# Padded and offset SBUF layouts for split weights and activations, a shared scratch tag for the rsqrt helper, and a regrouped matmul order in the second feed-forward block

A Trainium2 kernel in Tile, reviewed for correctness before it was run.

## The reference

~~~python
import math
import jax, jax.numpy as jnp
from jax import lax
import numpy as np
D_MODEL = 2048
BATCH = 1
SEQ = 256
DEPTH = 1
N_HEADS = 8
HEAD_DIM = 64
ATTN_W = N_HEADS * 2 * HEAD_DIM
Q_BLOCK = 128
CONV_CH = 1024
CONV_WIDTH = 31
NUM_BUCKETS = 32
MAX_DISTANCE = 128
D_FF = 5632
N_IN = 3 * ATTN_W + 2 * CONV_CH + 2 * D_MODEL
NEG_INF = -1e30
kernel_name = "hybrid_diffattn_conformer_conv_gated"
def rms_norm(x, g, eps=1e-6):
    xf = x.astype(jnp.float32)
    y = xf * lax.rsqrt(jnp.mean(xf * xf, axis=-1, keepdims=True) + eps)
    return (y * g.astype(jnp.float32)).astype(x.dtype)
def layer_norm(x, g, b, eps=1e-5):
    xf = x.astype(jnp.float32)
    mu = jnp.mean(xf, axis=-1, keepdims=True)
    var = jnp.mean(jnp.square(xf - mu), axis=-1, keepdims=True)
    y = (xf - mu) * lax.rsqrt(var + eps)
    return (y * g.astype(jnp.float32) + b.astype(jnp.float32)).astype(x.dtype)
def swiglu(h, w_gate, w_up, w_down):
    return (jax.nn.silu(h @ w_gate) * (h @ w_up)) @ w_down
def t5_bucket(n):
    max_exact = NUM_BUCKETS // 2
    nf = jnp.maximum(n, 1).astype(jnp.float32)
    large = max_exact + (jnp.log(nf / max_exact) / math.log(MAX_DISTANCE / max_exact)
                         * (NUM_BUCKETS - max_exact)).astype(jnp.int32)
    large = jnp.minimum(large, NUM_BUCKETS - 1)
    return jnp.where(n < max_exact, n, large)
def diff_attention(q1, q2, k1, k2, v, lam, rel_bias_table):
    B, H, S, dh = q1.shape
    dv = v.shape[-1]
    nb = S // Q_BLOCK
    scale = dh ** -0.5
    kpos = jnp.arange(S, dtype=jnp.int32)
    def to_blocks(t):
        return t.reshape(B, H, nb, Q_BLOCK, dh).transpose(2, 0, 1, 3, 4)
    def one_block(args):
        qb1, qb2, start = args
        qpos = start + jnp.arange(Q_BLOCK, dtype=jnp.int32)
        rel = qpos[:, None] - kpos[None, :]
        causal = rel >= 0
        bias = jnp.transpose(rel_bias_table[t5_bucket(jnp.maximum(rel, 0))],
                             (2, 0, 1)).astype(jnp.float32)
        def probs(qb, k):
            s = jnp.einsum('bhqd,bhkd->bhqk', qb, k).astype(jnp.float32) * scale + bias
            s = jnp.where(causal, s, NEG_INF)
            return jax.nn.softmax(s, axis=-1)
        a = probs(qb1, k1) - lam * probs(qb2, k2)
        return jnp.einsum('bhqk,bhkd->bhqd', a.astype(v.dtype), v)
    starts = jnp.arange(nb, dtype=jnp.int32) * Q_BLOCK
    out = lax.map(one_block, (to_blocks(q1), to_blocks(q2), starts))
    return out.transpose(1, 0, 3, 2, 4).reshape(B, S, H, dv)
def causal_depthwise_conv(u, w, b):
    C = u.shape[-1]
    y = lax.conv_general_dilated(
        u, w[:, None, :].astype(u.dtype), window_strides=(1,),
        padding=[(CONV_WIDTH - 1, 0)],
        dimension_numbers=('NWC', 'WIO', 'NWC'),
        feature_group_count=C)
    return y + b
def setup_inputs(seed: int = 0) -> dict:
    key = jax.random.key(seed)
    ks = jax.random.split(key, 32)
    f32 = jnp.float32
    def nrm(k, shape, scale):
        return jax.random.normal(k, shape, f32) * scale
    def gain(k, shape):
        return 1.0 + 0.02 * jax.random.normal(k, shape, f32)
    L, D = DEPTH, D_MODEL
    return {
        "x": nrm(ks[0], (BATCH, SEQ, D), 1.0),
        "ffn1_norm_g": gain(ks[1], (L, D)),
        "ffn1_w_gate": nrm(ks[2], (L, D, D_FF), D ** -0.5),
        "ffn1_w_up": nrm(ks[3], (L, D, D_FF), D ** -0.5),
        "ffn1_w_down": nrm(ks[4], (L, D_FF, D), D_FF ** -0.5),
        "mix_norm_g": gain(ks[5], (L, D)),
        "w_in": nrm(ks[6], (L, D, N_IN), D ** -0.5),
        "rel_bias_table": nrm(ks[7], (NUM_BUCKETS, N_HEADS), 0.5),
        "lambda_q1": nrm(ks[8], (L, HEAD_DIM), 0.1),
        "lambda_k1": nrm(ks[9], (L, HEAD_DIM), 0.1),
        "lambda_q2": nrm(ks[10], (L, HEAD_DIM), 0.1),
        "lambda_k2": nrm(ks[11], (L, HEAD_DIM), 0.1),
        "attn_head_norm_g": gain(ks[12], (L, 2 * HEAD_DIM)),
        "w_attn_branch": nrm(ks[13], (L, ATTN_W, D), ATTN_W ** -0.5),
        "conv_dw_w": nrm(ks[14], (L, CONV_WIDTH, CONV_CH), CONV_WIDTH ** -0.5),
        "conv_dw_b": nrm(ks[15], (L, CONV_CH), 0.02),
        "conv_ln_g": gain(ks[16], (L, CONV_CH)),
        "conv_ln_b": nrm(ks[17], (L, CONV_CH), 0.02),
        "w_conv_branch": nrm(ks[18], (L, CONV_CH, D), CONV_CH ** -0.5),
        "w_out": nrm(ks[19], (L, D, D), D ** -0.5),
        "ffn2_norm_g": gain(ks[20], (L, D)),
        "ffn2_w_gate": nrm(ks[21], (L, D, D_FF), D ** -0.5),
        "ffn2_w_up": nrm(ks[22], (L, D, D_FF), D ** -0.5),
        "ffn2_w_down": nrm(ks[23], (L, D_FF, D), D_FF ** -0.5),
        "final_norm_g": gain(ks[24], (D,)),
    }
def reference(x, ffn1_norm_g, ffn1_w_gate, ffn1_w_up, ffn1_w_down, mix_norm_g, w_in,
              rel_bias_table, lambda_q1, lambda_k1, lambda_q2, lambda_k2, attn_head_norm_g,
              w_attn_branch, conv_dw_w, conv_dw_b, conv_ln_g, conv_ln_b, w_conv_branch,
              w_out, ffn2_norm_g, ffn2_w_gate, ffn2_w_up, ffn2_w_down, final_norm_g):
    B, S, D = x.shape
    splits = np.cumsum([ATTN_W, ATTN_W, ATTN_W, CONV_CH, CONV_CH, D_MODEL]).tolist()
    for l in range(DEPTH):
        lam_init = 0.8 - 0.6 * math.exp(-0.3 * l)
        x = x + 0.5 * swiglu(rms_norm(x, ffn1_norm_g[l]), ffn1_w_gate[l], ffn1_w_up[l], ffn1_w_down[l])
        h = rms_norm(x, mix_norm_g[l])
        z = h @ w_in[l]
        q, k, v, glu_a, glu_b, gate_a, gate_c = jnp.split(z, splits, axis=-1)
        q = q.reshape(B, S, N_HEADS, 2, HEAD_DIM).transpose(3, 0, 2, 1, 4)
        k = k.reshape(B, S, N_HEADS, 2, HEAD_DIM).transpose(3, 0, 2, 1, 4)
        v = v.reshape(B, S, N_HEADS, 2 * HEAD_DIM).transpose(0, 2, 1, 3)
        lq1 = lambda_q1[l].astype(jnp.float32)
        lk1 = lambda_k1[l].astype(jnp.float32)
        lq2 = lambda_q2[l].astype(jnp.float32)
        lk2 = lambda_k2[l].astype(jnp.float32)
        lam = jnp.exp(jnp.sum(lq1 * lk1)) - jnp.exp(jnp.sum(lq2 * lk2)) + lam_init
        o = diff_attention(q[0], q[1], k[0], k[1], v, lam, rel_bias_table)
        o = rms_norm(o, attn_head_norm_g[l], eps=1e-5) * (1.0 - lam_init)
        attn_branch = o.reshape(B, S, ATTN_W) @ w_attn_branch[l]
        u = glu_a * jax.nn.sigmoid(glu_b)
        u = causal_depthwise_conv(u, conv_dw_w[l], conv_dw_b[l])
        u = jax.nn.silu(layer_norm(u, conv_ln_g[l], conv_ln_b[l]))
        conv_branch = u @ w_conv_branch[l]
        merged = jax.nn.sigmoid(gate_a) * attn_branch + jax.nn.sigmoid(gate_c) * conv_branch
        x = x + merged @ w_out[l]
        x = x + 0.5 * swiglu(rms_norm(x, ffn2_norm_g[l]), ffn2_w_gate[l], ffn2_w_up[l], ffn2_w_down[l])
    return rms_norm(x, final_norm_g)
_first_inputs = setup_inputs
def setup_inputs(seed=0):
    import zlib
    import numpy as np
    out = dict(_first_inputs(seed))
    spreads = {}
    factors = {'ffn1_norm_g': 5.607,
     'mix_norm_g': 3.693,
     'lambda_k1': 8.0,
     'lambda_q2': 8.0,
     'attn_head_norm_g': 200.0,
     'conv_dw_b': 14.682,
     'conv_ln_g': 200.0,
     'conv_ln_b': 200.0,
     'ffn2_norm_g': 32.533,
     'final_norm_g': 22.966}
    for name, (base, spread) in spreads.items():
        noise = np.random.default_rng([zlib.crc32(name.encode()), seed]).standard_normal(out[name].shape)
        drawn = base * np.exp(spread * noise) if base else spread * noise
        out[name] = __import__('jax').numpy.asarray(drawn.astype(out[name].dtype))
    for name, factor in factors.items():
        out[name] = (out[name] * factor).astype(out[name].dtype)
    return out
_narrow_inputs = setup_inputs
def setup_inputs(seed=0):
    out = dict(_narrow_inputs(seed))
    wider = {'attn_head_norm_g': 3.34, 'conv_ln_g': 3.51, 'conv_ln_b': 3.57, 'final_norm_g': 3.19}
    for name, times in wider.items():
        mean = out[name].mean()
        out[name] = (mean + times * (out[name] - mean)).astype(out[name].dtype)
    return out
_drawn_inputs = setup_inputs
def setup_inputs(seed=0):
    import zlib
    import numpy as np
    out = dict(_drawn_inputs(seed))
    spreads = {}
    factors = {}
    for name, (base, spread) in spreads.items():
        noise = np.random.default_rng([zlib.crc32(name.encode()), seed]).standard_normal(out[name].shape)
        drawn = base * np.exp(spread * noise) if base else spread * noise
        out[name] = __import__('jax').numpy.asarray(drawn.astype(out[name].dtype))
    for name, factor in factors.items():
        out[name] = (out[name] * factor).astype(out[name].dtype)
    return out
~~~

## The kernel before

This version passed the check below.

~~~python
import math
from contextlib import ExitStack
import concourse.bass as bass
import concourse.tile as tile
from concourse import mybir
from concourse.masks import make_identity
from concourse._compat import with_exitstack
F32 = mybir.dt.float32
F32R = mybir.dt.float32r
AF = mybir.ActivationFunctionType
ALU = mybir.AluOpType
AX = mybir.AxisListType
P = 128
T = 256
D = 2048
FF = 5632
H = 8
DH = 64
CH = 1024
KW = 31
KT = D // P
CK = 512
KU = 4
KH = 2
NEG = -1e30
LAM_INIT = 0.8 - 0.6 * math.exp(-0.3 * 0)
def bucket(n):
    if n < 16:
        return n
    return min(31, 16 + int(math.log(n / 16) / math.log(8) * 16))
def bcast_rows(ap, n):
    return bass.AP(tensor=ap.tensor, offset=ap.offset, ap=[[0, P], [1, n]])
class Weights:
    def __init__(self, nc, pool, units):
        self.nc, self.pool, self.units = nc, pool, units
        self.ahead, self.bufs, self.raw_bufs = 3, 4, 3
        self.raw, self.parts = {}, {}
        self.nl = self.ns = self.i = 0
        self.extra = {}
    def load_to(self, n, pieces=(KU,), after=None):
        while self.nl < min(n, len(self.units)):
            w = self.pool.tile([P, KU, CK], F32, name="w", tag="w", bufs=self.raw_bufs)
            k = 0
            for m in pieces:
                self.nc.sync.dma_start(out=w[:, k:k + m], in_=self.units[self.nl][:, k:k + m])
                k += m
                if after is not None:
                    after(k)
            self.raw[self.nl] = w
            self.nl += 1
    def split_first(self):
        wh = self.pool.tile([P, KH, CK], F32R, name="wh", tag="wh", bufs=self.bufs)
        wl = self.pool.tile([P, KH, CK], F32R, name="wl", tag="wl", bufs=self.bufs)
        for k in range(KH):
            w = self.raw[0][:, k]
            self.nc.scalar.activation(wh[:, k], w, AF.Copy)
            self.nc.vector.tensor_tensor(wl[:, k], w, wh[:, k].bitcast(F32), ALU.subtract)
        self.parts[0] = (wh, wl)
        self.ns = 1
    def split_to(self, n):
        while self.ns < min(n, len(self.units) * KU // KH):
            h = self.ns
            u, k = divmod(h * KH, KU)
            self.load_to(u + 1)
            w = self.raw[u][:, k:k + KH]
            if h in self.extra:
                wh, wl = self.extra[h]
            else:
                wh = self.pool.tile([P, KH, CK], F32R, name="wh", tag="wh", bufs=self.bufs)
                wl = self.pool.tile([P, KH, CK], F32R, name="wl", tag="wl", bufs=self.bufs)
            self.nc.scalar.activation(wh, w, AF.Copy)
            self.nc.vector.tensor_tensor(wl, w, wh.bitcast(F32), ALU.subtract)
            self.parts[h] = (wh, wl)
            self.ns += 1
            if k + KH == KU:
                del self.raw[u]
                self.load_to(u + 1 + self.raw_bufs)
    def next(self, held=0):
        i = self.i
        n = i + 1 + self.ahead - held
        if self.extra and n > min(self.extra) and i <= max(self.extra):
            n = min(n + len(self.extra), max(self.extra) + 1 + self.bufs)
        self.split_to(n)
        self.i += 1
        return self.parts.pop(i)
def units_of(w, r0, nk, c0):
    return [w[c0 // CK, u] for u in range(r0 // KU, (r0 + nk) // KU)]
class Side:
    def __init__(self):
        self.jobs = []
    def add(self, gen, rate, delay=0):
        self.jobs.append([gen, rate, -delay * rate])
    def tick(self, n=1):
        for job in list(self.jobs):
            job[2] += n * job[1]
            while job[2] >= 1:
                job[2] -= 1
                if next(job[0], self) is self:
                    self.jobs.remove(job)
                    break
    def finish(self):
        while self.jobs:
            self.tick()
@with_exitstack
def block_kernel(
    ctx: ExitStack,
    tc: tile.TileContext,
    x, g1, w1g, w1u, w1d, gm, w_in, table, lq1, lk1, lq2, lk2, head_g, w_attn,
    conv_w, conv_b, ln_g, ln_b, w_conv, w_out, g2, w2g, w2u, w2d, final_g, out,
):
    nc = tc.nc
    const = ctx.enter_context(tc.tile_pool(name="const", bufs=1))
    big = ctx.enter_context(tc.tile_pool(name="big", bufs=1))
    wpool = ctx.enter_context(tc.tile_pool(name="wpool", bufs=2))
    work = ctx.enter_context(tc.tile_pool(name="work", bufs=2))
    small = ctx.enter_context(tc.tile_pool(name="small", bufs=3))
    dram = ctx.enter_context(tc.tile_pool(name="dram", bufs=1, space=bass.MemoryType.DRAM))
    psum = ctx.enter_context(tc.tile_pool(name="psum", bufs=5, space=bass.MemoryType.PSUM))
    pmisc = ctx.enter_context(tc.tile_pool(name="pmisc", bufs=3, space=bass.MemoryType.PSUM))
    ctx.enter_context(tc.manual_schedule())
    groups = [[0, 1, 2, 3], [4, 5, 6, 7], [8, 9, 10]]
    def up_units(wg, wu, grp):
        us = []
        for fc in grp:
            us += units_of(wg, 0, KT, fc * CK) + units_of(wu, 0, KT, fc * CK)
        return us
    def down_units(wd, grp):
        us = []
        for dc in range(4):
            us += units_of(wd, grp[0] * 4, len(grp) * 4, dc * CK)
        return us
    in_cols = [4096, 4608, 3072, 3584, 0, 1024, 2048, 512, 1536, 2560]
    in_cols += [5120 + dc * CK for dc in range(8)]
    units = []
    for grp in groups:
        units += up_units(w1g, w1u, grp) + down_units(w1d, grp)
    for c in in_cols:
        units += units_of(w_in, 0, KT, c)
    for w in (w_attn, w_conv):
        for dc in range(4):
            units += units_of(w, 0, 8, dc * CK)
    for dc in range(4):
        units += units_of(w_out, 0, KT, dc * CK)
    for grp in groups[:2]:
        units += up_units(w2g, w2u, grp) + down_units(w2d, grp)
    units += up_units(w2g, w2u, groups[2]) + down_units(w2d, [8, 9])
    last0 = len(units) * KU // KH
    units += down_units(w2d, [10])
    W = Weights(nc, wpool, units)
    g1_sb = const.tile([P, KT], F32, name="g1_sb")
    nc.sync.dma_start(out=g1_sb, in_=g1)
    xT = big.tile([P, KT, T], F32, name="xT")
    def load_x(k0, k1):
        nc.sync.dma_start(out=xT[:, k0:k1], in_=x[:, k0:k1])
    load_x(0, 2)
    W.load_to(1, pieces=(1, 1, 2), after=lambda k: load_x(2, 4) if k == 2 else None)
    for u in range(1, 3):
        load_x(4 * u, 4 * u + 2)
        W.load_to(u + 1, pieces=(2, 2), after=lambda k: load_x(4 * u + 2, 4 * u + 4) if k == 2 else None)
    load_x(12, 16)
    def load_small(src, shape, name):
        t = const.tile(shape, F32, name=name)
        nc.gpsimd.dma_start(out=t, in_=src)
        return t
    warm = small.tile([P, 1], F32, name="warm", bufs=1)
    nc.vector.memset(warm, 1.0)
    nc.scalar.activation(warm, warm, AF.Silu)
    ident = const.tile([P, P], F32, name="ident")
    make_identity(nc, ident)
    ones = const.tile([P, P], F32, name="ones")
    nc.gpsimd.memset(ones, 1.0 / D)
    def region(r, i, shape, dtype, name):
        return big.tile(shape, dtype, name=name, tag=f"{r}{i}")
    def split_halves(r, name):
        return [region(r, i, [P, 8, 2 * T], F32R, f"{name}{i}") for i in range(2)]
    def split_pair(r, name):
        halves = split_halves(r, name)
        return lambda kt: halves[kt // 8][:, kt % 8, :]
    def split_scaled(dst, src, g):
        nc.scalar.activation(dst[:, 0:T], src, AF.Copy, scale=g)
        yield
        nc.vector.scalar_tensor_tensor(dst[:, T:2 * T], src, g, dst[:, 0:T].bitcast(F32), ALU.mult, ALU.subtract)
    def split(dst, src):
        nc.scalar.activation(dst[:, 0:T], src, AF.Copy)
        yield
        nc.vector.tensor_tensor(dst[:, T:2 * T], src, dst[:, 0:T].bitcast(F32), ALU.subtract)
    def tmp():
        return work.tile([P, T], F32, name="t", tag="t", bufs=5)
    def add_square(acc, src, first, square=None):
        dst = acc if first else tmp()
        if square is None:
            nc.scalar.activation(dst, src, AF.Square)
        else:
            square.tensor_tensor(dst, src, src, ALU.mult)
        if not first:
            nc.gpsimd.tensor_tensor(acc, acc, dst, ALU.add)
    def rsqrt(dst, src, scale, eps):
        shape = list(dst.shape)
        v = work.tile(shape, F32, name="rs_v", tag=f"rsv{shape[-1]}", bufs=1)
        t = work.tile(shape, F32, name="rs_t", tag=f"rst{shape[-1]}", bufs=1)
        nc.vector.tensor_scalar(v, src, scale, eps, ALU.mult, ALU.add)
        nc.scalar.activation(dst, v, AF.Sqrt)
        yield
        nc.vector.reciprocal(dst, dst)
        yield
        nc.vector.tensor_tensor(t, dst, dst, ALU.mult)
        nc.vector.tensor_tensor(t, t, v, ALU.mult)
        yield
        nc.vector.tensor_scalar(t, t, -0.5, 1.5, ALU.mult, ALU.add)
        nc.vector.tensor_tensor(dst, dst, t, ALU.mult)
        yield
    def mean_d(acc):
        ps = pmisc.tile([P, CK], F32, name="ps_mean", tag="misc")
        nc.tensor.matmul(ps[:, 0:T], lhsT=ones, rhs=acc, start=True, stop=True)
        return ps[:, 0:T]
    def norm_tiles(name):
        acc = work.tile([P, T], F32, name=f"acc_{name}", tag="acc", bufs=1)
        rstd = work.tile([P, T], F32, name=f"rstd_{name}", tag="rstd", bufs=2)
        return acc, rstd
    def rstd_steps(acc, rstd, n, eps):
        yield from rsqrt(rstd, mean_d(acc), D / n, eps)
    side = Side()
    flows = []
    def tick(n=1):
        for f in list(flows):
            if next(f, flows) is flows:
                flows.remove(f)
        side.tick(n)
    def lin(nk, xs, evac, before=None):
        ps = [psum.tile([P, CK], F32, name="ps_mm", tag="mm") for _ in range(4)]
        us = [[u] for u in range(nk // KH - 2)] + [[nk // KH - 2, nk // KH - 1]]
        for pair in us:
            parts = []
            for u in pair:
                if before is not None:
                    before(u)
                parts.append(W.next(held=len(parts)))
            def high(ct, i):
                kt = pair[0] * KH + i
                w = parts[i // KH][0][:, i % KH, ct * P:(ct + 1) * P]
                nc.tensor.matmul(ps[ct], lhsT=w, rhs=xs(kt), start=(kt == 0), stop=(kt == nk - 1))
            def low(ct, i):
                kt = pair[0] * KH + i
                w = parts[i // KH][1][:, i % KH, ct * P:(ct + 1) * P]
                nc.tensor.matmul(ps[ct][:, T:2 * T], lhsT=w, rhs=xs(kt)[:, 0:T], start=False, stop=False)
            if before is not None and pair == [0]:
                for i in range(KH):
                    for ct in range(4):
                        high(ct, i)
                for ct in range(4):
                    for i in range(KH):
                        low(ct, i)
                tick(4)
                continue
            for ct in range(4):
                for i in range(len(pair) * KH):
                    if pair[0] * KH + i < nk - 1:
                        high(ct, i)
                        low(ct, i)
                    else:
                        low(ct, i)
                        high(ct, i)
                if len(pair) > 1:
                    flows.append(evac(ct, ps[ct]))
                tick(len(pair))
    def tok_products(ps, wh, wl, k0, xs, tt, first, last):
        for kk in range(KH):
            X = xs(k0 + kk)
            hi, lo = X[:, tt * P:(tt + 1) * P], X[:, T + tt * P:T + (tt + 1) * P]
            nc.tensor.matmul(ps, lhsT=hi, rhs=wl[:, kk, :], start=(first and kk == 0), stop=False)
            nc.tensor.matmul(ps, lhsT=hi, rhs=wh[:, kk, :], start=False, stop=False)
            nc.tensor.matmul(ps, lhsT=lo, rhs=wh[:, kk, :], start=False, stop=(last and kk == KH - 1))
    def lin_tok(nk, xs, evac):
        ps = [psum.tile([P, CK], F32, name="ps_mm", tag="mm") for _ in range(2)]
        nu = nk // KH
        for u in range(nu):
            wh, wl = W.next()
            for tt in range(2):
                tok_products(ps[tt], wh, wl, u * KH, xs, tt, u == 0, u == nu - 1)
                if u == nu - 1:
                    flows.append(evac(tt, ps[tt]))
                tick(2)
    def halves_sum(dst, ps, scale=1.0):
        r = work.tile([P, T], F32, name="rh", tag="rh", bufs=3)
        nc.scalar.activation(r, ps[:, T:2 * T], AF.Copy, scale=scale)
        if scale == 1.0:
            nc.vector.tensor_tensor(dst, ps[:, 0:T], r, ALU.add)
        else:
            nc.vector.scalar_tensor_tensor(dst, ps[:, 0:T], scale, r, ALU.mult, ALU.add)
    def ffn_up(h, rstd, grp, a, before=None, late=None):
        s_2 = None
        def pair_of(ci, s_t):
            def gate_act(ct):
                s = s_t[:, ct, :]
                nc.vector.tensor_tensor(s, s, rstd, ALU.mult)
                yield
                nc.scalar.activation(s, s, AF.Silu)
                nc.gpsimd.tensor_tensor(s, s, rstd, ALU.mult)
            def gate_evac(ct, ps):
                halves_sum(s_t[:, ct, :], ps)
                if late is None or ci > 0:
                    yield from gate_act(ct)
                else:
                    yield
            def gate_late():
                yield from late
                for ct in range(4):
                    yield from gate_act(ct)
            def up_evac(ct, ps):
                t = tmp()
                halves_sum(t, ps)
                nc.vector.tensor_tensor(t, t, s_t[:, ct, :], ALU.mult)
                yield
                yield from split(a(ci * 4 + ct), t)
            lin(KT, h, gate_evac, before if ci == 0 else None)
            if late is not None and ci == 0:
                side.add(gate_late(), 0.5)
            lin(KT, h, up_evac)
        for ci in range(len(grp)):
            if ci % 2 == 0:
                s_2 = big.tile([P, 2, 4, T], F32, name="s_t", tag="y")
            pair_of(ci, s_2[:, ci % 2])
    def residual_evac(dc, scale, last):
        def evac(ct, ps):
            kt = dc * 4 + ct
            nc.vector.scalar_tensor_tensor(xT[:, kt, :], ps[:, 0:T], scale, xT[:, kt, :], ALU.mult, ALU.add)
            nc.vector.scalar_tensor_tensor(xT[:, kt, :], ps[:, T:2 * T], scale, xT[:, kt, :], ALU.mult, ALU.add)
            if last is not None:
                yield from last(kt)
            yield
        return evac
    def next_norm(h, acc, g):
        def f(kt):
            yield
            add_square(acc, xT[:, kt, :], kt == 0)
            yield from split_scaled(h(kt), xT[:, kt, :], g[:, kt:kt + 1])
        return f
    h1 = split_pair("P", "h1_")
    acc1, rstd1 = norm_tiles("1")
    def split_x(kt):
        fs = [split_scaled(h1(kt + k), xT[:, kt + k, :], g1_sb[:, kt + k:kt + k + 1]) for k in range(2)]
        for f in fs:
            next(f)
        for f in fs:
            next(f, None)
        for k in range(2):
            add_square(acc1, xT[:, kt + k, :], kt + k == 0, square=nc.gpsimd)
    def start(u):
        if u == 0:
            W.ahead = 1
            split_x(0)
            W.split_first()
        if u < 7:
            split_x(2 * u + 2)
        else:
            W.ahead = 3
    loads = {}
    def late_loads():
        for name, src, shape in (
            ("gm", gm, [P, KT]), ("g2", g2, [P, KT]), ("cw", conv_w, [P, 8, KW]), ("cb", conv_b, [P, 8]),
            ("lng", ln_g, [P, 8]), ("lnb", ln_b, [P, 8]), ("gh", bcast_rows(head_g, P), [P, P]),
            ("tab", table, [H, 32]),
        ):
            loads[name] = load_small(src, shape, f"{name}_sb")
            yield
        lam = work.tile([P, 4, DH], F32, name="lam", tag="aw", bufs=1)
        for i, src in enumerate((lq1, lk1, lq2, lk2)):
            nc.gpsimd.dma_start(out=lam[:, i], in_=bcast_rows(src, DH))
            yield
        loads["lam"] = lam
    side.add(late_loads(), 0.2, delay=64)
    row_1 = dram.tile([H, 384], F32, name="row_1")
    row_d = dram.tile([H, P, 385], F32, name="row_d")
    def bias_rows():
        row = work.tile([H, 384], F32, name="bias_row", tag="s2", bufs=1)
        nc.gpsimd.memset(row[:, 256:384], NEG)
        rel = 0
        while rel < 256:
            end = rel
            while end < 256 and bucket(end) == bucket(rel):
                end += 1
            b = bucket(rel)
            nc.gpsimd.tensor_copy(row[:, 256 - end:256 - rel], loads["tab"][:, b:b + 1].broadcast_to([H, end - rel]))
            rel = end
            yield
        nc.gpsimd.dma_start(out=row_1, in_=row)
        yield
        spread = big.tile([P, H, 384], F32, name="spread", tag="sga")
        for h in range(0, H, 2):
            nc.gpsimd.dma_start(out=spread[:, h:h + 2], in_=bass.AP(tensor=row_1.tensor, offset=row_1.offset + h * 384,
                                                                  ap=[[0, P], [1, 2 * 384]]))
            yield
        for h in range(0, H, 2):
            nc.gpsimd.dma_start(out=row_d[h:h + 2, :, 0:384].rearrange("h p c -> p h c"), in_=spread[:, h:h + 2])
            yield
    side.add(bias_rows(), 0.1, delay=256)
    hm = accm = rstdm = None
    for gi, grp in enumerate(groups):
        a = split_pair("Q", "a1_")
        if gi == 0:
            ffn_up(h1, rstd1, grp, a, start, rstd_steps(acc1, rstd1, D, 1e-6))
        else:
            ffn_up(h1, rstd1, grp, a)
        last = None
        if gi == len(groups) - 1:
            hm = split_pair("P", "hm_")
            accm, rstdm = norm_tiles("m")
            last = next_norm(hm, accm, loads["gm"])
        for dc in range(4):
            lin(len(grp) * 4, a, residual_evac(dc, 0.5, last))
    rstd_tok = small.tile([P, 2], F32, name="rstd_tok", bufs=1)
    def token_rstd():
        yield from rstd_steps(accm, rstdm, D, 1e-6)
        ps_rt = pmisc.tile([P, CK], F32, name="ps_rt", tag="misc")
        for _ in range(4):
            yield
        for tt in range(2):
            nc.tensor.matmul(ps_rt[:, tt:tt + 1], lhsT=rstdm[:, tt * P:(tt + 1) * P], rhs=ident[:, 0:1],
                             start=True, stop=True)
        nc.vector.tensor_copy(rstd_tok, ps_rt[:, 0:2])
        yield
    side.add(token_rstd(), 0.5, delay=10)
    neglam = small.tile([P, 1], F32, name="neglam", bufs=1)
    U0 = KW - 1
    u_sb = big.tile([P, 8 * (U0 + T) + 16], F32, name="u_sb")
    u_sb = u_sb[:, 0:8 * (U0 + T)].rearrange("p (c t) -> p c t", c=8)
    y_sb = big.tile([P, 8, T], F32, name="y_sb", tag="y")
    def mixer_setup():
        e12 = small.tile([P, 2], F32, name="e12", bufs=1)
        for j in range(2):
            pr = loads["lam"][:, 2 * j]
            nc.vector.tensor_tensor(pr, pr, loads["lam"][:, 2 * j + 1], ALU.mult)
            nc.vector.tensor_reduce(e12[:, j:j + 1], pr, AX.X, ALU.add)
        nc.scalar.activation(e12, e12, AF.Exp)
        nc.vector.tensor_tensor(neglam, e12[:, 0:1], e12[:, 1:2], ALU.subtract)
        nc.vector.tensor_scalar(neglam, neglam, LAM_INIT, -1.0, ALU.add, ALU.mult)
        nc.vector.tensor_scalar(loads["gh"], loads["gh"], 1.0 - LAM_INIT, None, ALU.mult)
        yield
        nc.gpsimd.memset(u_sb[:, :, 0:U0], 0.0)
        yield
    side.add(mixer_setup(), 1.0, delay=32)
    sb = big.tile([P, 8, T], F32, name="sb", tag="sga")
    def glu_b_evac(c):
        def evac(ct, ps):
            t = tmp()
            halves_sum(t, ps)
            nc.vector.tensor_tensor(t, t, rstdm, ALU.mult)
            yield
            nc.scalar.activation(sb[:, c * 4 + ct, :], t, AF.Sigmoid)
            nc.vector.tensor_tensor(sb[:, c * 4 + ct, :], sb[:, c * 4 + ct, :], rstdm, ALU.mult)
            yield
        return evac
    def glu_a_evac(c):
        def evac(ct, ps):
            t = tmp()
            halves_sum(t, ps)
            nc.vector.tensor_tensor(u_sb[:, c * 4 + ct, U0:U0 + T], t, sb[:, c * 4 + ct, :], ALU.mult)
            yield
        return evac
    attn_done = []
    cT = None
    def conv():
        nonlocal cT
        for b in range(0, 8, 2):
            for j in range(KW):
                for ct in (b, b + 1):
                    w, src, y = loads["cw"][:, ct, j:j + 1], u_sb[:, ct, j:j + T], y_sb[:, ct, :]
                    if j == 0:
                        nc.vector.tensor_scalar(y, src, w, loads["cb"][:, ct:ct + 1], ALU.mult, ALU.add)
                    else:
                        nc.vector.scalar_tensor_tensor(y, src, w, y, ALU.mult, ALU.add)
                    yield
        fold = u_sb[:, :, 0:T]
        def fold_sum(dst, src):
            nc.vector.tensor_tensor(fold[:, 0:4], src[:, 0:4], src[:, 4:8], ALU.add)
            yield
            nc.vector.tensor_tensor(fold[:, 0:2], fold[:, 0:2], fold[:, 2:4], ALU.add)
            yield
            nc.vector.tensor_tensor(dst, fold[:, 0], fold[:, 1], ALU.add)
            for _ in range(4):
                yield
        def each_half(op, row):
            for c in (0, 4):
                nc.vector.tensor_tensor(y_sb[:, c:c + 4], y_sb[:, c:c + 4],
                                        row.unsqueeze(1).broadcast_to([P, 4, T]), op)
                yield
        acc, rs = norm_tiles("c")
        yield from fold_sum(acc, y_sb)
        mu = work.tile([P, T], F32, name="mu", tag=f"rsv{T}", bufs=1)
        nc.scalar.activation(mu, mean_d(acc), AF.Copy, scale=D / CH)
        yield
        yield from each_half(ALU.subtract, mu)
        for c in (0, 4):
            nc.scalar.activation(fold[:, c:c + 4], y_sb[:, c:c + 4], AF.Square)
            yield
        acc2 = work.tile([P, T], F32, name="acc_c2", tag="acc", bufs=1)
        yield from fold_sum(acc2, fold)
        yield from rstd_steps(acc2, rs, CH, 1e-5)
        yield from each_half(ALU.mult, rs)
        for ct in range(8):
            nc.scalar.activation(y_sb[:, ct, :], y_sb[:, ct, :], AF.Silu,
                                 bias=loads["lnb"][:, ct:ct + 1], scale=loads["lng"][:, ct:ct + 1])
            yield
        while not attn_done:
            yield
        cT = region("Q", 1, [P, 8, 2 * T], F32R, "cT")
        for c in (0, 4):
            nc.scalar.activation(cT[:, c:c + 4, 0:T], y_sb[:, c:c + 4], AF.Copy)
            yield
            nc.vector.tensor_tensor(cT[:, c:c + 4, T:2 * T], y_sb[:, c:c + 4], cT[:, c:c + 4, 0:T].bitcast(F32),
                                    ALU.subtract)
            yield
        yield from gate_sigmoid(1)
    lin(KT, hm, glu_b_evac(0))
    lin(KT, hm, glu_b_evac(1))
    lin(KT, hm, glu_a_evac(0))
    lin(KT, hm, glu_a_evac(1))
    side.add(conv(), 0.62, delay=4)
    qk = region("Q", 0, [P, 2, H, T], F32, "qk")
    vo = region("Q", 1, [P, 2, 2, CH], F32, "vo")
    v_sb, o_sb = vo[:, 0], vo[:, 1]
    def qk_evac(which, c):
        def evac(ct, ps):
            if which == 0:
                halves_sum(qk[:, 0, c * 4 + ct, :], ps, scale=DH ** -0.5)
            else:
                t = tmp()
                halves_sum(t, ps)
                nc.vector.tensor_tensor(qk[:, 1, c * 4 + ct, :], t, rstdm, ALU.mult)
            yield
        return evac
    def v_evac(c):
        def evac(tt, ps):
            nc.scalar.activation(v_sb[:, tt, c * CK:(c + 1) * CK], ps, AF.Copy, scale=rstd_tok[:, tt:tt + 1])
            yield
        return evac
    ss = small.tile([P, 2 * H], F32, name="ss", bufs=1)
    oT = None
    sg = None
    bt = {}
    def bias_load(h):
        if h < H:
            bt[h] = work.tile([P, T], F32, name="bt", tag="bt", bufs=2)
            nc.gpsimd.dma_start(out=bt[h], in_=bass.AP(tensor=row_d.tensor, offset=row_d.offset + h * P * 385 + 127,
                                                       ap=[[384, P], [1, T]]))
    def attn_steps():
        items = [(h, qb) for h in range(H) for qb in range(2)]
        rcs, aws, awTs = {}, {}, {}
        def scores(i):
            h, qb = items[i]
            if qb == 0 and h > 0:
                bias_load(h + 1)
            nk = (qb + 1) * P
            ps = [pmisc.tile([P, CK], F32, name="ps_s", tag="misc") for _ in range(2)]
            for j in range(2):
                js = slice(j * DH, (j + 1) * DH)
                nc.tensor.matmul(ps[j][:, 0:nk], lhsT=qk[js, 0, h, qb * P:(qb + 1) * P],
                                 rhs=qk[js, 1, h, 0:nk], start=True, stop=True)
            yield
            s = work.tile([P, 2, T], F32, name="s_att", tag="s2", bufs=1)
            for j in range(2):
                nc.vector.scalar_tensor_tensor(s[:, j, 0:nk], ps[j][:, 0:nk], rstd_tok[:, qb:qb + 1],
                                               bt[h][:, T - nk:T], ALU.mult, ALU.add)
            mx = small.tile([P, 2], F32, name="mx")
            nc.vector.tensor_reduce(mx, s[:, :, 0:nk], AX.X, ALU.max, negate=True)
            for _ in range(4):
                yield
            sm = small.tile([P, 2], F32, name="sm")
            for j in range(2):
                nc.scalar.activation(s[:, j, 0:nk], s[:, j, 0:nk], AF.Exp, bias=mx[:, j:j + 1],
                                     accum_out=sm[:, j:j + 1])
            for _ in range(4):
                yield
            weights(i, s, sm)
        def weights(i, s, sm):
            h, qb = items[i]
            nk = (qb + 1) * P
            rcs[i] = rc = small.tile([P, 2], F32, name="rc")
            nc.vector.reciprocal(rc, sm)
            cc = small.tile([P, 1], F32, name="cc")
            nc.vector.scalar_tensor_tensor(cc, rc[:, 1:2], neglam, sm[:, 0:1], ALU.mult, ALU.mult)
            aws[i] = aw = work.tile([P, T], F32, name="aw", tag="aw", bufs=1)
            nc.vector.scalar_tensor_tensor(aw[:, 0:nk], s[:, 1, 0:nk], cc, s[:, 0, 0:nk], ALU.mult, ALU.add)
        def turn(i):
            h, qb = items[i]
            nk = (qb + 1) * P
            aw = aws.pop(i)
            ps_t = pmisc.tile([P, CK], F32, name="ps_at", tag="misc")
            for kb in range(qb + 1):
                nc.tensor.transpose(ps_t[:, kb * P:(kb + 1) * P], aw[:, kb * P:(kb + 1) * P], ident)
            yield
            awTs[i] = awT = work.tile([P, T], F32, name="awT", tag="awT", bufs=1)
            nc.scalar.copy(awT[:, 0:nk], ps_t[:, 0:nk])
        def product(i):
            h, qb = items[i]
            awT, rc = awTs.pop(i), rcs.pop(i)
            ps_o = pmisc.tile([P, CK], F32, name="ps_o", tag="misc")
            for kb in range(qb + 1):
                nc.tensor.matmul(ps_o[:, 0:P], lhsT=awT[:, kb * P:(kb + 1) * P],
                                 rhs=v_sb[:, kb, h * P:(h + 1) * P], start=(kb == 0), stop=(kb == qb))
            yield
            os_ = o_sb[:, qb, h * P:(h + 1) * P]
            nc.scalar.activation(os_, ps_o[:, 0:P], AF.Copy, scale=rc[:, 0:1])
            sq = tmp()
            nc.scalar.activation(sq[:, 0:P], os_, AF.Square, accum_out=ss[:, qb * H + h:qb * H + h + 1])
        run = []
        for i in range(len(items) + 1):
            for phase in range(12):
                if phase == 0 and i < len(items):
                    run.append(scores(i))
                elif phase == 3 and i > 0:
                    run.append(turn(i - 1))
                elif phase == 9 and i > 0:
                    run.append(product(i - 1))
                for f in list(run):
                    if next(f, run) is run:
                        run.remove(f)
                yield
    def attn_finish():
        nonlocal oT
        rs = small.tile([P, 2 * H], F32, name="rs_o", bufs=1)
        for _ in rsqrt(rs, ss, 1.0 / P, 1e-5):
            yield
            yield
        oT = region("Q", 0, [P, 8, 2 * T], F32R, "oT")
        ps = {}
        for i in range(0, H + 4, 2):
            if i < H:
                for h in (i, i + 1):
                    for qb in range(2):
                        os_ = o_sb[:, qb, h * P:(h + 1) * P]
                        nc.vector.scalar_tensor_tensor(os_, os_, rs[:, qb * H + h:qb * H + h + 1], loads["gh"],
                                                       ALU.mult, ALU.mult)
                    yield
            h = i - 2
            if 0 <= h < H:
                ps[h] = pmisc.tile([P, CK], F32, name="ps_tr", tag="misc")
                for k in range(2):
                    for qb in range(2):
                        nc.tensor.transpose(ps[h][:, k * T + qb * P:k * T + (qb + 1) * P],
                                            o_sb[:, qb, (h + k) * P:(h + k + 1) * P], ident)
            yield
            h = i - 4
            if 0 <= h < H:
                src = ps[h].rearrange("p (k t) -> p k t", k=2)
                nc.scalar.activation(oT[:, h:h + 2, 0:T], src, AF.Copy)
                yield
                nc.vector.tensor_tensor(oT[:, h:h + 2, T:2 * T], src, oT[:, h:h + 2, 0:T].bitcast(F32), ALU.subtract)
            yield
    def gate_sigmoid(i):
        for tt in range(2):
            for c in (0, D // 2):
                nc.scalar.activation(sg[i][:, tt, c:c + D // 2], sg[i][:, tt, c:c + D // 2], AF.Sigmoid)
                yield
    def attention():
        yield from attn_steps()
        yield from attn_finish()
        attn_done.append(True)
        while len(gates_done) < 4:
            yield
        yield from gate_sigmoid(0)
        attn_gate.append(True)
    gates_done, attn_gate = [], []
    bias_load(0)
    bias_load(1)
    for hb in range(2):
        if hb == 1:
            side.add(attention(), 0.75, delay=4)
        lin(KT, hm, qk_evac(0, hb))
        lin(KT, hm, qk_evac(1, hb))
        lin_tok(KT, hm, v_evac(hb))
    sg = [big.tile([P, 2, D], F32, name=f"sg{i}", tag=f"sg{'ac'[i]}") for i in range(2)]
    def gate_evac(i, dc):
        def evac(tt, ps):
            nc.scalar.activation(sg[i][:, tt, dc * CK:(dc + 1) * CK], ps, AF.Copy, scale=rstd_tok[:, tt:tt + 1])
            yield
        return evac
    for i in range(2):
        for dc in range(4):
            lin_tok(KT, hm, gate_evac(i, dc))
            gates_done.append(True)
    while not attn_gate:
        side.tick()
    mg_halves = split_halves("P", "mg_")
    def branch_evac(i, dc):
        def evac(tt, ps):
            g = [sg[k][:, tt, dc * CK:(dc + 1) * CK] for k in range(2)]
            nc.vector.tensor_tensor(g[i], ps, g[i], ALU.mult)
            yield
            if i == 1:
                nc.vector.tensor_tensor(g[1], g[0], g[1], ALU.add)
                yield
                yield
                ps_t = pmisc.tile([P, CK], F32, name="ps_mg", tag="misc")
                for k in range(4):
                    nc.tensor.transpose(ps_t[:, k * P:(k + 1) * P], g[1][:, k * P:(k + 1) * P], ident)
                yield
                m = mg_halves[dc // 2][:, dc % 2 * 4:dc % 2 * 4 + 4]
                src = ps_t.rearrange("p (k t) -> p k t", k=4)
                hi, lo = m[:, :, tt * P:(tt + 1) * P], m[:, :, T + tt * P:T + (tt + 1) * P]
                nc.scalar.activation(hi, src, AF.Copy)
                yield
                nc.vector.tensor_tensor(lo, src, hi.bitcast(F32), ALU.subtract)
        return evac
    for dc in range(4):
        lin_tok(8, lambda kt: oT[:, kt, :], branch_evac(0, dc))
    side.finish()
    for dc in range(4):
        lin_tok(8, lambda kt: cT[:, kt, :], branch_evac(1, dc))
    def mg(kt):
        return mg_halves[kt // 8][:, kt % 8, :]
    h2 = split_pair("Q", "h2_")
    acc2, rstd2 = norm_tiles("2")
    after = next_norm(h2, acc2, loads["g2"])
    for dc in range(4):
        lin(KT, mg, residual_evac(dc, 1.0, after))
    side.add(rstd_steps(acc2, rstd2, D, 1e-6), 0.5, delay=10)
    x2 = big.tile([P, 2, D], F32, name="x2", tag="sga")
    fg = big.tile([P, D], F32, name="fg", tag="sgc")
    def to_tokens():
        nc.gpsimd.dma_start(out=fg, in_=bcast_rows(final_g, D))
        for kt in range(0, KT, 2):
            for tt in range(2):
                ps = pmisc.tile([P, CK], F32, name="ps_tr", tag="misc")
                for k in range(2):
                    nc.tensor.transpose(ps[:, k * P:(k + 1) * P], xT[:, kt + k, tt * P:(tt + 1) * P], ident)
                nc.scalar.copy(x2[:, tt, kt * P:(kt + 2) * P], ps[:, 0:T])
                yield
    side.add(to_tokens(), 0.25, delay=36)
    def add_down(dc):
        def evac(tt, ps):
            xs = x2[:, tt, dc * CK:(dc + 1) * CK]
            nc.vector.scalar_tensor_tensor(xs, ps, 0.5, xs, ALU.mult, ALU.add)
            yield
        return evac
    for gi, grp in enumerate(groups):
        a = split_pair("P", "a2_")
        ffn_up(h2, rstd2, grp, a)
        if gi < 2:
            for dc in range(4):
                lin_tok(len(grp) * 4, a, add_down(dc))
    qh = region("Q", 0, [P, 4, KH, CK], F32R, "qh")
    ql = region("Q", 1, [P, 4, KH, CK], F32R, "ql")
    for i in range(4):
        W.extra[last0 + i] = (qh[:, i], ql[:, i])
    eps_t = small.tile([P, 1], F32, name="eps_t", bufs=1)
    nc.vector.memset(eps_t, 1e-6)
    def warm_sqrt():
        nc.scalar.activation(warm, eps_t, AF.Sqrt)
        yield
    side.add(warm_sqrt(), 1.0, delay=16)
    nc.gpsimd.tensor_scalar(fg, fg, -0.5, None, ALU.mult)
    for dc in range(4):
        lin_tok(8, a, add_down(dc))
    ssf = small.tile([P, 2, 5], F32, name="ssf", bufs=1)
    ms = small.tile([P, 2], F32, name="msf", bufs=1)
    rf = small.tile([P, 2], F32, name="rf", bufs=1)
    yf = small.tile([P, 2], F32, name="yf", bufs=1)
    out_v = out.rearrange("(t p) d -> p t d", p=P)
    parts = []
    for tt in range(2):
        v, y, r = ms[:, tt:tt + 1], yf[:, tt:tt + 1], rf[:, tt:tt + 1]
        for n, (c0, c1) in enumerate(((0, 512), (512, 1024), (1024, 1536), (1536, 1792), (1792, 2048))):
            dc = c0 // CK
            if tt == 0 and dc == len(parts):
                parts.append([W.next() for _ in range(KU // KH)])
            if n < 4:
                ps = psum.tile([P, CK], F32, name="ps_mm", tag="mm")
            else:
                ps = pmisc.tile([P, CK], F32, name="ps_mm2", tag="misc")
            ps = ps[:, 0:c1 - c0]
            for k, (wh, wl) in enumerate(parts[dc]):
                ws = [w[:, :, c0 - dc * CK:c1 - dc * CK] for w in (wh, wl)]
                tok_products(ps, *ws, 8 + k * KH, a, tt, k == 0, k == KU // KH - 1)
            xs = x2[:, tt, c0:c1]
            nc.vector.scalar_tensor_tensor(xs, ps, 0.5, xs, ALU.mult, ALU.add)
            sq = work.tile([P, CK], F32, name="sqf", tag="s2", bufs=1)
            nc.scalar.activation(sq[:, 0:c1 - c0], xs, AF.Square, accum_out=ssf[:, tt, n:n + 1])
            if dc < 3:
                nc.gpsimd.tensor_tensor(xs, xs, fg[:, c0:c1], ALU.mult)
            if n == 3:
                nc.vector.tensor_reduce(v, ssf[:, tt, 0:4], AX.X, ALU.add)
                nc.vector.tensor_scalar(v, v, 1.0 / D, 1e-6, ALU.mult, ALU.add)
        nc.vector.tensor_scalar(v, ssf[:, tt, 4:5], 1.0 / D, v, ALU.mult, ALU.add)
        nc.scalar.activation(y, v, AF.Sqrt)
        nc.vector.reciprocal(y, y)
        nc.vector.scalar_tensor_tensor(r, y, y, v, ALU.mult, ALU.mult)
        nc.vector.scalar_tensor_tensor(r, r, -3.0, y, ALU.add, ALU.mult)
        for dc in (1, 0, 3, 2):
            xs = x2[:, tt, dc * CK:(dc + 1) * CK]
            if dc == 3:
                nc.vector.scalar_tensor_tensor(xs, xs, r, fg[:, dc * CK:(dc + 1) * CK], ALU.mult, ALU.mult)
            elif dc == 1:
                nc.vector.tensor_scalar(xs, xs, r, None, ALU.mult)
            else:
                nc.scalar.activation(xs, xs, AF.Copy, scale=r)
            nc.sync.dma_start(out=out_v[:, tt, dc * CK:(dc + 1) * CK], in_=xs)
_NAMES = ["x", "ffn1_norm_g", "ffn1_w_gate", "ffn1_w_up", "ffn1_w_down", "mix_norm_g", "w_in", "rel_bias_table",
          "lambda_q1", "lambda_k1", "lambda_q2", "lambda_k2", "attn_head_norm_g", "w_attn_branch", "conv_dw_w",
          "conv_dw_b", "conv_ln_g", "conv_ln_b", "w_conv_branch", "w_out", "ffn2_norm_g", "ffn2_w_gate",
          "ffn2_w_up", "ffn2_w_down", "final_norm_g"]
def _lay_out(name, a):
    import numpy as np
    a = np.asarray(a)
    if name != "rel_bias_table" and name != "final_norm_g":
        a = a[0]
    if name in ("ffn1_norm_g", "mix_norm_g", "ffn2_norm_g", "conv_dw_b", "conv_ln_g", "conv_ln_b"):
        a = a.reshape(-1, P).T
    elif a.ndim == 2 and a.shape[0] % (KU * P) == 0:
        a = a.reshape(a.shape[0] // (KU * P), KU, P, a.shape[1] // CK, CK).transpose(3, 0, 2, 1, 4)
    elif name == "x":
        a = a.reshape(T, KT, P).transpose(2, 1, 0)
    elif name == "conv_dw_w":
        a = a.reshape(KW, CH // P, P).transpose(2, 1, 0)
    elif name == "rel_bias_table":
        a = a.T
    return np.ascontiguousarray(a)
def kernel(**inputs):
    import numpy as np
    import concourse.bacc as bacc
    from concourse.bass_utils import run_bass_kernel_spmd
    nc = bacc.Bacc("TRN2", target_bir_lowering=False, num_devices=1)
    arrays, args = {}, []
    for name in _NAMES:
        a = _lay_out(name, inputs[name])
        arrays[f"in_{name}_dram"] = a
        args.append(nc.dram_tensor(f"in_{name}_dram", a.shape, mybir.dt.from_np(a.dtype), kind="ExternalInput").ap())
    args.append(nc.dram_tensor("out_0_dram", (T, D), F32, kind="ExternalOutput").ap())
    with tile.TileContext(nc) as tc:
        block_kernel(tc, *args)
    r = run_bass_kernel_spmd(nc, [arrays], core_ids=[0])
    return r.results[0]["out_0_dram"].reshape(1, T, D)
~~~

## The change

The change shifts where the split weight halves start inside their slots and pads each row of the split activation tiles, so that successive operands start at varied SBUF addresses. The space is paid for by cutting the `t` scratch tag from five buffers to four and by drawing the rsqrt helper's temporary from that same tag. In the second feed-forward block, `lin` gains an `apart` mode that issues all the high-part matmuls of a weight half before all the low-part ones, with the same number of ticks for side work.

~~~diff
--- before.py
+++ after.py
@@ -47,11 +47,14 @@
                 if after is not None:
                     after(k)
             self.raw[self.nl] = w
             self.nl += 1
+    def half(self, name, h):
+        t = self.pool.tile([P, KH * CK + 24], F32R, name=name, tag=name, bufs=self.bufs)
+        o = 8 * ((h + h // 8) % 4)
+        return t[:, o:o + KH * CK].rearrange("p (k c) -> p k c", k=KH)
     def split_first(self):
-        wh = self.pool.tile([P, KH, CK], F32R, name="wh", tag="wh", bufs=self.bufs)
-        wl = self.pool.tile([P, KH, CK], F32R, name="wl", tag="wl", bufs=self.bufs)
+        wh, wl = self.half("wh", 0), self.half("wl", 0)
         for k in range(KH):
             w = self.raw[0][:, k]
             self.nc.scalar.activation(wh[:, k], w, AF.Copy)
             self.nc.vector.tensor_tensor(wl[:, k], w, wh[:, k].bitcast(F32), ALU.subtract)
@@ -65,10 +68,9 @@
             w = self.raw[u][:, k:k + KH]
             if h in self.extra:
                 wh, wl = self.extra[h]
             else:
-                wh = self.pool.tile([P, KH, CK], F32R, name="wh", tag="wh", bufs=self.bufs)
-                wl = self.pool.tile([P, KH, CK], F32R, name="wl", tag="wl", bufs=self.bufs)
+                wh, wl = self.half("wh", h), self.half("wl", h)
             self.nc.scalar.activation(wh, w, AF.Copy)
             self.nc.vector.tensor_tensor(wl, w, wh.bitcast(F32), ALU.subtract)
             self.parts[h] = (wh, wl)
             self.ns += 1
@@ -171,9 +173,9 @@
     nc.gpsimd.memset(ones, 1.0 / D)
     def region(r, i, shape, dtype, name):
         return big.tile(shape, dtype, name=name, tag=f"{r}{i}")
     def split_halves(r, name):
-        return [region(r, i, [P, 8, 2 * T], F32R, f"{name}{i}") for i in range(2)]
+        return [region(r, i, [P, 8, 2 * T + 8], F32R, f"{name}{i}")[:, :, 0:2 * T] for i in range(2)]
     def split_pair(r, name):
         halves = split_halves(r, name)
         return lambda kt: halves[kt // 8][:, kt % 8, :]
     def split_scaled(dst, src, g):
@@ -184,9 +186,9 @@
         nc.scalar.activation(dst[:, 0:T], src, AF.Copy)
         yield
         nc.vector.tensor_tensor(dst[:, T:2 * T], src, dst[:, 0:T].bitcast(F32), ALU.subtract)
     def tmp():
-        return work.tile([P, T], F32, name="t", tag="t", bufs=5)
+        return work.tile([P, T], F32, name="t", tag="t", bufs=4)
     def add_square(acc, src, first, square=None):
         dst = acc if first else tmp()
         if square is None:
             nc.scalar.activation(dst, src, AF.Square)
@@ -196,9 +198,9 @@
             nc.gpsimd.tensor_tensor(acc, acc, dst, ALU.add)
     def rsqrt(dst, src, scale, eps):
         shape = list(dst.shape)
         v = work.tile(shape, F32, name="rs_v", tag=f"rsv{shape[-1]}", bufs=1)
-        t = work.tile(shape, F32, name="rs_t", tag=f"rst{shape[-1]}", bufs=1)
+        t = tmp()[:, 0:shape[-1]]
         nc.vector.tensor_scalar(v, src, scale, eps, ALU.mult, ALU.add)
         nc.scalar.activation(dst, v, AF.Sqrt)
         yield
         nc.vector.reciprocal(dst, dst)
@@ -225,9 +227,9 @@
         for f in list(flows):
             if next(f, flows) is flows:
                 flows.remove(f)
         side.tick(n)
-    def lin(nk, xs, evac, before=None):
+    def lin(nk, xs, evac, before=None, apart=False):
         ps = [psum.tile([P, CK], F32, name="ps_mm", tag="mm") for _ in range(4)]
         us = [[u] for u in range(nk // KH - 2)] + [[nk // KH - 2, nk // KH - 1]]
         for pair in us:
             parts = []
@@ -250,8 +252,16 @@
                 for ct in range(4):
                     for i in range(KH):
                         low(ct, i)
                 tick(4)
+                continue
+            if apart and len(pair) == 1:
+                for f in (high, low):
+                    for ct in range(4):
+                        for i in range(KH):
+                            f(ct, i)
+                        if ct % 2 == 1:
+                            tick()
                 continue
             for ct in range(4):
                 for i in range(len(pair) * KH):
                     if pair[0] * KH + i < nk - 1:
@@ -286,9 +296,9 @@
         if scale == 1.0:
             nc.vector.tensor_tensor(dst, ps[:, 0:T], r, ALU.add)
         else:
             nc.vector.scalar_tensor_tensor(dst, ps[:, 0:T], scale, r, ALU.mult, ALU.add)
-    def ffn_up(h, rstd, grp, a, before=None, late=None):
+    def ffn_up(h, rstd, grp, a, before=None, late=None, apart=False):
         s_2 = None
         def pair_of(ci, s_t):
             def gate_act(ct):
                 s = s_t[:, ct, :]
@@ -311,12 +321,12 @@
                 halves_sum(t, ps)
                 nc.vector.tensor_tensor(t, t, s_t[:, ct, :], ALU.mult)
                 yield
                 yield from split(a(ci * 4 + ct), t)
-            lin(KT, h, gate_evac, before if ci == 0 else None)
+            lin(KT, h, gate_evac, before if ci == 0 else None, apart)
             if late is not None and ci == 0:
                 side.add(gate_late(), 0.5)
-            lin(KT, h, up_evac)
+            lin(KT, h, up_evac, apart=apart)
         for ci in range(len(grp)):
             if ci % 2 == 0:
                 s_2 = big.tile([P, 2, 4, T], F32, name="s_t", tag="y")
             pair_of(ci, s_2[:, ci % 2])
@@ -734,9 +744,9 @@
             yield
         return evac
     for gi, grp in enumerate(groups):
         a = split_pair("P", "a2_")
-        ffn_up(h2, rstd2, grp, a)
+        ffn_up(h2, rstd2, grp, a, apart=True)
         if gi < 2:
             for dc in range(4):
                 lin_tok(len(grp) * 4, a, add_down(dc))
     qh = region("Q", 0, [P, 4, KH, CK], F32R, "qh")
~~~

## The check

The check is the build for the chip, then a run in the instruction-level simulator with its race detector on. The run must end, and the outputs must be finite and agree with the reference within bounds. The ways it can end:

A. it passes
B. a data race: two accesses to the same memory (SBUF, PSUM or DRAM) that nothing orders, a PSUM bank conflict among them
C. a semaphore race: a wait that different increments can meet, or an increment or clear that is not ordered with a wait and can change what the wait sees
D. deadlock or hang: instructions wait on each other for ever, whether the build finds the cycle, the simulator stops, or the run times out
E. NaN or inf turns up in an output or on the way
F. wrong values: finite, but they differ from the reference by more than the check allows
G. a read of memory that was never written or still holds another tile's data, or an access out of bounds
H. the build refuses the kernel: no space, an operand or instruction that the hardware rules do not allow, or a check of the builder such as low-precision accumulation
I. the chip stops the program with an error

## The review, before the run

**Scratch tag `t`, now four slots (riskiest).** Under the manual schedule, a first write that needs a slot whose last reader comes later in the code could deadlock. The live tiles therefore have to be counted.
- `up_evac` holds its tile for three flow steps. Flows are stepped oldest first, one step per tick, so flow 0 does its last read before flow 2 first writes. At most two are live.
- `glu_b_evac` holds its tile for two steps, with the same bound.
- `glu_a_evac`, `qk_evac`, `add_square` and `product` finish with theirs inside one step.
- `rsqrt` calls `tmp()` early, but the slot is taken at `nc.vector.tensor_tensor(t, dst, dst, ALU.mult)`. It is freed one yield later, after `tensor_tensor(dst, dst, t, ...)`.

The rsqrt calls were placed against the other users:
- `gate_late` and `rstd2` run during early `lin` pairs, when no evacuation takes a `t`.
- `token_rstd` starts at about tick 12 and finishes its rsqrt by about tick 18. The first `glu_b` evacuation comes after 24 ticks.
- As a loose bound, the rsqrt in `conv` meets at most one `qk_evac` tile and one `sq`.
- The rsqrt in `attn_finish` can meet at most the one in `conv`.

The peak is three, so every slot wait points backward in program order. Even strict rotation over four slots would hold. The view `tmp()[:, 0:shape[-1]]` (256 or 16 columns) is fully written before it is read.

**Space.** The weight halves grow by 24 floats × 8 slots = 768 B per partition. The `P0`, `P1`, `Q0` and `Q1` slots grow by 8 × 8 × 4 = 256 B each, 1024 B in all. Savings are 1024 B (`t`), 1024 B (`rst256`) and 64 B (`rst16`). The net is −320 B. Both new sizes, 4192 B and 16640 B, are multiples of 32.

**`half` bounds and types.** `o` is 0, 8, 16 or 24, and 24 + 1024 = 1048 is exactly the tile width. The start stays a multiple of 32 B. The view is `[P, 2, 512]`, which matches `w`. Slicing a rearranged view already worked for `u_sb`, and `bitcast` on strided views already worked for `hi`. The pad is neither written nor read.

**Weight slot reuse.** `next` splits up to half i+3. That reuses the slot of half i−1, whose matmuls were all issued earlier. `apart` finishes both parts of a half before the next `W.next`. The `held` and `extra` logic is untouched.

**Padded activation tiles.** All users index `[:, kt % 8, :]` or `[:, a:b]` and then columns inside 0:512. Rows are 520 floats apart, but each matmul operand is contiguous within its row. `qk`, `vo`, `oT`, `cT`, `qh` and `ql` keep 4096 floats in a slot that now holds 4160. A slot is sized by the largest tile of its tag.

**`apart` matmul order.** Single pairs cover kt 0 to 11, so `stop` stays in the combined last pair. For kt = 0, `high` with `start=True` on the whole bank is issued for each `ct` before any `low` on `ps[ct][:, T:2 * T]`. The written-bits are therefore set before the low product accumulates. Four groups stay open at once, but each in its own bank. The Trainium skill's page "PSUM — Partial Sum Buffer" says a starting matmul clears bits only over its own bank and the quadrants it writes. The closures `high` and `low` run in the iteration that defines them.

**PSUM slots.** Each evacuation reads its bank in its first step, in the tick right after it is appended. Four new banks out of five never wait on a later instruction.

**Ticks.** `apart` ticks at `ct` 1 and 3 in each of two passes, so four per pair as before. The second norm's `rstd_steps` (rate 0.5, delay 10) issues its last write at tick 18, ahead of the first `gate_act` after tick 24. `to_tokens` sees an unchanged tick rate. The remaining `h2` writes finish within the first few ticks, long before kt 12 to 15 are read.

**Numerics.** Only the order of fp32 additions changes in one half of a bank.

Least trusted place: the four-slot `t` tag with the longer-lived rsqrt tile. The count of three closes it.

A 92%, B 1%, C 0.5%, D 2.5%, E 0.5%, F 1%, G 1%, H 1%, I 0.5%

Forecast: A

## The result

The version passed the check. It also gave the right result on a Trainium2 chip.

## Which parts matter

Each of these was run through the same check:

- the change without its part at lines 69 to 175 (from `wh = self.pool.tile([P, KH, CK], F32R, name="wh", tag="wh", bufs=self.`) of the kernel before: passed the check
- the change without its part at lines 188 to 200 (from `return work.tile([P, T], F32, name="t", tag="t", bufs=5)`) of the kernel before: was refused by the build ("ValueError: Not enough space for pool "work" with 19.125 kb per partition, max_allocated=0 in MemoryType.SB. There was 18.21875 kb per partition left /   Pool allocated at kernel.py:117 /   line 840, in kernel: block_kernel(tc, *args)")

## Why

**Space.** The run without the part at lines 188 to 200 decides this. With `bufs=5` for tag `t` and a separate `rst` tag, the build refused: "work" needed 19.125 kb and 18.21875 kb was left. The tags of `work` sum to exactly 19 KiB plus two 64-byte tiles, which is 19.125 kb.

The change removes one 1 KiB `t` slot, the 1 KiB `rst256` tile and the 64-byte `rst16` tile. That leaves 17.0625 kb in `work` and 1184 B for `small`, which is allocated after it. With each tile rounded up to 32 B, `small` takes about 832 B. By the same count, either large saving alone would leave at most 160 B for `small`, so both are needed (not run).

**Tag `t` with four slots.** What matters is whether any first write needs a slot whose last reader stands later in code order.
- In `up_evac` a tile is last read at its flow's third step, in `split`. `tick` steps the oldest flow first, so that read precedes the first write of the flow two places behind. Two tiles are live.
- The tile in `rsqrt` is first written at `nc.vector.tensor_tensor(t, dst, dst, ALU.mult)` and last read one resumption later, at `nc.vector.tensor_tensor(dst, dst, t, ALU.mult)`. As a loose bound it overlaps at most a `qk_evac` tile and the `sq` of `product`.

So no more than three of the four slots are live at once; this is an upper bound, not an exact count. A scratch tile held over many more yields could have pushed a later write onto a slot whose reader came after it in code order, which can be a deadlock over slots. `tmp()[:, 0:shape[-1]]` is wholly written before it is read, so its unused columns never matter.

**Offsets in `half`.** The offset `o` is at most 24, and 24 + 1024 equals the tile width `KH * CK + 24`. Without the `+ 24`, the slice at any non-zero offset would run past the tile. Starts stay multiples of 32 B, so the fp32 operands stay aligned.

The run without the part at lines 69 to 175 (the offsets in `split_to` and the padded activation rows) also passed. That padding is therefore not needed for correctness, and its effect on speed is not shown.

**`apart` order.** For `kt == 0`, `high` writes the whole bank with `start=True`, and only the second pass issues `low` into `ps[ct][:, T:2 * T]`. On a chip, with the passes as `(low, high)`, the starting matmul would overwrite the first low products, which would then be missing from the sum (not run).

Four groups are open at once, each in its own bank. The Trainium skill's page "PSUM — Partial Sum Buffer" says that a starting matmul clears bits only in its own bank and the quadrants it writes, so the groups cannot disturb one another.

The test `len(pair) == 1` keeps the last pair in the old order, where `low` precedes the stopping `high` and the evacuations are queued. If `apart` had caught that pair, its `continue` would have skipped `flows.append(evac(ct, ps[ct]))`, and the results would never have left PSUM (not run).

**Weight slots.** Both passes over a weight half end before the next `W.next`, which splits ahead at most into the slot of the half before it.

**Not settled.** No run isolates `apart` or changes the slot count of `t` alone. The bound of three live tiles comes from reading the code.

## On a chip

The result states that the version also gave the right output on a Trainium2 chip, so the values are confirmed there. A simulator pass alone would leave timing open, and nothing shown says whether the new offsets or the new matmul order make the kernel faster.

## The review in hindsight

The forecast was right. Two steps decided it. One was the count of live `t` tiles, "The peak is three, so every slot wait points backward in program order". The other was the space balance of "−320 B" against a version that had built. The refused run bears out the second: the padding does not fit without the savings in `work`.

The review also put `start=True` before any `low` and saw that the last pair keeps its order.

One sentence was stated without a count, though nothing shown contradicts it: "Even strict rotation over four slots would hold". The argument did not need it.

## What to carry to other kernels

When padding is paid for by shrinking other buffers, add up both sides in bytes per partition and include the pools allocated afterwards. In the run without the savings, the build refused the kernel for space.

When a helper moves onto a shared scratch tag, count the tiles live between first write and last read over every generator that can interleave with it.

When matmuls of an accumulation group are reordered, check that the starting one still comes first in its bank, since it resets the written-bits of the whole bank in the quadrants it writes.
